# A change to a kernel

A Trainium2 kernel in raw Bass. Each change is traced through the code before it is run; then its result is given, and at the end why.

## The inputs

From the reference program:

~~~python
D_MODEL = 1024
BATCH = 1
SEQ = 128
DEPTH = 1
DEC_BATCH = 1
DEC_SEQ = 512
PAST_LEN = 128
GRID_W = 64
N_FOUR_GROUPS = 4
FOUR_GROUP = 128
FOUR_W = N_FOUR_GROUPS * FOUR_GROUP
N_HEADS = 4
HEAD_K = 128
HEAD_V = 128
HGRN_K_W = N_HEADS * HEAD_K
HGRN_V_W = N_HEADS * HEAD_V
D_FF = 2816
CHUNK = 32
N_MOD = 9
EPS = 1e-6
IN_COLS = FOUR_W + 3 * HGRN_K_W + 2 * HGRN_V_W + 2 * D_MODEL
kernel_name = "hybrid_fnet_hgrn2_macaron_diffusion_step"
_drawn_inputs = setup_inputs
def setup_inputs(seed: int = 0) -> dict:
    key = jax.random.key(seed)
    ks = jax.random.split(key, 17)
    n = jax.random.normal
    f32 = jnp.float32
    return {
        "x_prompt": n(ks[0], (BATCH, SEQ, D_MODEL), f32),
        "x_sample": n(ks[1], (DEC_BATCH, DEC_SEQ, D_MODEL), f32),
        "state_hgrn": 0.5 * n(ks[2], (DEC_BATCH, DEPTH, 2, N_HEADS, HEAD_K, HEAD_V), f32),
        "c": n(ks[3], (DEC_BATCH, D_MODEL), f32),
        "c_ctx": n(ks[4], (D_MODEL,), f32),
        "w_mod": 0.5 * D_MODEL ** -0.5 * n(ks[5], (DEPTH, D_MODEL, N_MOD * D_MODEL), f32),
        "b_mod": 0.01 * n(ks[6], (DEPTH, N_MOD * D_MODEL), f32),
        "norm_pre": 1.0 + 0.05 * n(ks[7], (DEPTH, 3, D_MODEL), f32),
        "norm_post": 1.0 + 0.05 * n(ks[8], (DEPTH, 3, D_MODEL), f32),
        "ffn_w_in": D_MODEL ** -0.5 * n(ks[9], (DEPTH, 2, D_MODEL, 2 * D_FF), f32),
        "ffn_w_out": D_FF ** -0.5 * n(ks[10], (DEPTH, 2, D_FF, D_MODEL), f32),
        "w_in": D_MODEL ** -0.5 * n(ks[11], (DEPTH, D_MODEL, IN_COLS), f32),
        "w_four": FOUR_W ** -0.5 * n(ks[12], (DEPTH, FOUR_W, D_MODEL), f32),
        "hgrn_gain": 1.0 + 0.05 * n(ks[13], (DEPTH, HGRN_V_W), f32),
        "w_hgrn": HGRN_V_W ** -0.5 * n(ks[14], (DEPTH, HGRN_V_W, D_MODEL), f32),
        "w_out": D_MODEL ** -0.5 * n(ks[15], (DEPTH, D_MODEL, D_MODEL), f32),
        "lb_logits": 0.5 * n(ks[16], (DEPTH + 1, 2, HGRN_K_W), f32),
    }
def setup_inputs(seed=0):
    import zlib
    import numpy as np
    out = dict(_drawn_inputs(seed))
    spreads = {}
    factors = {'state_hgrn': 8.0, 'norm_post': 3.451, 'hgrn_gain': 6.248}
    for name, (base, spread) in spreads.items():
        noise = np.random.default_rng([zlib.crc32(name.encode()), seed]).standard_normal(out[name].shape)
        drawn = base * np.exp(spread * noise) if base else spread * noise
        out[name] = __import__('jax').numpy.asarray(drawn.astype(out[name].dtype))
    for name, factor in factors.items():
        out[name] = (out[name] * factor).astype(out[name].dtype)
    return out
~~~

## The kernel

This version passes the check below. Parts that the changes do not touch are left out, as marked.

~~~python
import concourse.bass as bass
from concourse import mybir
P = 128
D = 1024
KT = D // P
CTX, LAT = 128, 512
T = CTX + LAT
HALF = T // 2
QT = T // 4
NCH = T // P
DFF = 2816
FT = DFF // P
NH = 4
NMOD = 9
EPS = 1e-6
TB = T * 4
WIDE = 512
W_IN_Q, W_IN_ZF, W_IN_ZB, W_IN_V, W_IN_G, W_IN_GA, W_IN_GB = 512, 1024, 1536, 2048, 2560, 3072, 4096
fp32 = mybir.dt.float32
fp32r = mybir.dt.float32r
u8 = mybir.dt.uint8
ACT = mybir.ActivationFunctionType
# ... lines 23 to 49 stand in the diff
MERGE += [("br", n) for n in range(EARLY_GATES)]
MERGE += [(kind, n) for n in range(EARLY_GATES, KT) for kind in ("ga", "gb", "br")]
MOD_EARLY = 4
MOD_LATE = NMOD * D // 512 - MOD_EARLY
MOD_LATE_FREE = MOD_LATE
KEYS = [(0, 0), (0, 1), (0, 2), (0, 3), (1, 0), (1, 2), (1, 3), (1, 4)]
HB = 33
NEAR = 5
NLAT = 8 * HB
NF = NLAT + CTX
def plan():
    base, buf, free, order, need, fresh = {}, [], [], [], [], []
    held, landed = {}, {}
    for name, count, ring, again in STAGES:
        base[name] = len(buf)
        for n in range(count):
            i = len(buf)
            s = ring[n % len(ring)]
            buf.append(s)
            if again:
                free.append(None)
                order.append(order[i - count])
                need.append(None)
            else:
                free.append(held.get(s, -1))
                if name in SEVENTHS:
                    order.append(None)
                else:
                    order.append(len(fresh))
                    fresh.append(i)
                two_loads = name[:2] in ("vu", "wo") or name[:3] == "out" or (name == "merge" and MERGE[n][0] == "br")
                landed[s] = landed.get(s, 0) + (32 if two_loads else 16)
                need.append(landed[s])
            held[s] = i
    base["end"] = len(buf)
    half = FT // 2
    for f in ("0", "1"):
        free[base[f"out{f}A"] + 3] = base[f"out{f}A"] - 1
        free[base[f"out{f}B"] + 1] = base[f"out{f}A"] + half + 5
        free[base[f"out{f}B"] + 2] = base[f"out{f}A"] + half + 9
    for n, k in ((0, 11), (2, 14), (4, 17), (6, 21), (7, 21)):
        free[base["vuA"] + n] = base["out0B"] + half + k // 2
# ... lines 92 to 101 stand in the diff
                       t_const, t_dft, t_mask, y_prompt, y_sample, new_state):
    BASE, BUF, FREE, ORDER, NEED, FRESH = plan()
    FIRST_LO = [(0, 0), (1, 0), (2, 0), (0, 1), (1, 1), (2, 1)]
    LO_DVE = [BASE["out0B"] + m for m in (3, 7, 10, 13, 17)]
    LO_DVE += [BASE["out1B"] + m for m in (3, 6, 9, 12, 15, 18, 20, 21)]
    top = [(nc.sbuf_base + 31) // 32 * 32]
    def place(name, shape, dtype, at=None):
        size = mybir.dt.size(dtype)
        for n in shape[1:]:
            size *= n
        if at is None:
            at = top[0]
            top[0] = (at + size + 31) // 32 * 32
        return nc.alloc_sbuf_tensor_at(name, shape, dtype, offset=at)
    XTOK = place("XTOK", [P, NCH, D], fp32)
    h_at = top[0]
    Hhi = place("Hhi", [P, KT, T], fp32r)
    Hlo = place("Hlo", [P, KT, T], fp32r)
    YB = place("YB", [P, KT, T], fp32, at=h_at)
    HL32 = place("HL32", [P, KT, T], fp32, at=h_at + KT * TB)
    mid_at = top[0]
    Mhi = place("Mhi", [P, FT, T], fp32r)
    Mlo = place("Mlo", [P, FT, T], fp32r)
    M32 = place("M32", [P, FT, T], fp32, at=mid_at)
    slab_at = [top[0] + 8192 * s for s in range(3)]
    top[0] += 3 * 8192
    TT = [place(f"TT{s}", [P, T], fp32) for s in (0, 1)]
    tt2_at = top[0]
    TT.append(place("TT2", [P, T], fp32))
    ident = place("ident", [P, P + 32], fp32)
    ones_d = place("ones_d", [P, 32], fp32)
    SEL = place("SEL", [P, 4, P], fp32)
    RQ = place("RQ", [P, QT], fp32)
    VA = place("VA", [P, 120], fp32)
    VB = place("VB", [P, 36], fp32)
    MV = place("MV", [P, NMOD * KT, 2], fp32)
    Avec = place("Avec", [P, 3, KT, 2], fp32)
    Gvec = place("Gvec", [P, 3, KT, 2], fp32)
    LB = place("LB", [P, 5, 8], fp32)
    ST = place("ST", [P, 8, NCH], fp32)
    spare = place("spare", [P, 4], fp32)
    near_mask = place("near_mask", [P, NEAR, 32], u8)
    GROW = place("GROW", [48, P], fp32)
    assert top[0] <= nc.sbuf_usable_end, (top[0], nc.sbuf_usable_end)
    def tile_at(n):
        return mid_at + n * TB
    def slab_buffer(name, at, row=P):
        step = KT * P * 4 if row == P else P * 4
        hi = place(f"{name}_hi", [P, KT, row], fp32r, at=at)
        lo = place(f"{name}_lo", [P, KT, row], fp32r, at=at + step)
        full = place(f"{name}_in", [P, KT, row], fp32, at=at + step)
        return hi[:, :, 0:P], lo[:, :, 0:P], full[:, :, 0:P]
    FIXED = [slab_buffer(f"W{s}", slab_at[s]) for s in range(3)]
    FIXED.append(slab_buffer("W3", h_at + KT * TB, T))
    FIXED += [slab_buffer(f"W{s}", tile_at(n), T) for s, n in ((4, FT + 4), (5, FT + 12))]
    KEPT = {
        "vuA": [slab_buffer(f"V{n}", tile_at(8) + 8192 * n) for n in range(5)],
        "woA": [slab_buffer(f"O{n}", at) for n, at in enumerate(
            (tile_at(20), tile_at(31), tile_at(31) + 8192, tile_at(24), tile_at(24) + 8192))],
        "in1A": [slab_buffer(f"I{n}", at) for n, at in enumerate(
# ... lines 162 to 167 stand in the diff
    RING = [(place(f"S_hi{n}", [P, KH, P], fp32r, at=ring_at + 4096 * n),
             place(f"S_lo{n}", [P, KH, P], fp32r, at=ring_at + 4096 * n + 2048),
             place(f"S_in{n}", [P, KH, P], fp32, at=ring_at + 4096 * n + 2048)) for n in range(4)]
    W = []
    for name, count, _, _ in STAGES:
        W += [FIXED[s] if s < 6 else EXTRA if s == 11 else SEVENTH if s == 12 else KEPT[name][s - 6] for s in BUF[len(W):len(W) + count]]
    JUNK = place("JUNK", [P, WIDE], fp32, at=tt2_at)
    DFTS = place("DFTS", [P, 512], fp32, at=tt2_at)
    XH = place("XH", [P, KT, T], fp32, at=tile_at(0))
    rowsA = place("rowsA", [120, P], fp32, at=tile_at(8))
    rowsB = place("rowsB", [36, P], fp32, at=tile_at(8) + 512)
    modrow = [place(f"modrow{r}", [P, 512], fp32, at=tile_at(8) + 1024 + 2048 * r) for r in range(2)]
    late_at = [tile_at(MOD_LATE_FREE), tile_at(FT + MOD_LATE_FREE)]
    early_at = late_at[0] + 16384 + 2 * 2048
    modw = [place(f"modw{s}", [P, KT, 512], fp32, at=at)
            for s, at in enumerate((h_at + KT * TB, early_at, early_at + 16384, early_at + 2 * 16384))]
    modl = [place(f"modl{s}", [P, KT, 512], fp32, at=late_at[s]) for s in (0, 1)]
    modrowl = place("modrowl", [P, 512], fp32, at=late_at[0] + 16384)
    S2 = place("S2", [P, KT, 62], fp32, at=late_at[0] + 16384 + 2048)
    VT = place("VT", [P, NCH, WIDE], fp32, at=tile_at(0))
    UT = place("UT", [P, NCH, WIDE], fp32, at=tile_at(4))
    QD = place("QD", [P, 2, 2, T], fp32, at=tile_at(8))
    KD = place("KD", [P, 2, 2, T], fp32, at=tile_at(12))
    FD = place("FD", [P, 2, 2, T], fp32, at=tile_at(16))
    GT = place("GT", [P, NH, T], fp32, at=tile_at(20))
    AT = place("AT", [P, T], fp32, at=tile_at(24))
    UM = place("UM", [P, 2, WIDE], fp32, at=tile_at(24))
    KX = [place(f"KX{n}", [P, T], fp32, at=tile_at(25 + n)) for n in range(2)]
    OSQ = place("OSQ", [P, T], fp32, at=tile_at(27))
    ATN = place("ATN", [P, NCH, 32], fp32, at=tile_at(27))
    KTOK = place("KTOK", [P, 8, P], fp32, at=tile_at(28))
# ... lines 199 to 244 left out
    def sem(name):
        if name not in sems:
            sems[name] = nc.alloc_semaphore(name)
        return sems[name]
# ... lines 249 to 252 left out
    OUT_A, OUT_B = ("out0A", "woA", "out1A"), ("out0B", "woB", "out1B")
# ... lines 254 to 265 left out
    def y_need(b, t, blk):
        grp = int(t > 2)
        if t in (2, 4):
            return slab_done, BASE[out_stage(b, grp)] + (blk + 1) * out_slabs(b)
# ... lines 270 to 276 left out
    def level_ap(tensor, hd, first, tokens, h):
        base = tensor[:, 0, hd % 2, first:first + tokens]
        return bass.AP(base.tensor, base.offset,
# ... lines 280 to 282 left out
    def ring_entries():
        s1, s2, s4, spare_one = 0, 1, 2, 3
        entries = []
        for _ in range(SEVEN):
# ... lines 287 to 293 left out
    def seven_slabs(f, p):
        i = BASE[SEVENTHS[f]] + 2 * p
# ... lines 296 to 303 left out
    def _(sp):
        sp.dma_start(XTOK[:, 0, :], x_prompt[0]).then_inc(sem("x_in0"), 16)
        for t in range(1, NCH):
            sp.dma_start(XTOK[:, t, :], x_sample[0, (t - 1) * P:t * P, :]).then_inc(sem(f"x_in{t}"), 16)
        wm = w_mod[0].rearrange("(k p) n -> p k n", p=P)
        def load_early_mod(i):
            n = MOD_ROUNDS[i // 2][i % 2]
            sp.dma_start(modw[i][:, :, :], wm[:, :, n * 512:(n + 1) * 512]).then_inc(sem(f"modw_in{i}"), 16)
        def load(i, k0, kn, src):
            if FREE[i] >= 0:
                sp.wait_ge(slab_done, FREE[i] + 1)
            sp.dma_start(W[i][2][:, k0:k0 + kn, :], src).then_inc(raw_full[BUF[i]], 16)
        def load_wide(i, w, k, first_col):
            if FREE[i] >= 0:
                sp.wait_ge(slab_done, FREE[i] + 1)
            s = BUF[i]
            for kk in range(2):
                sp.dma_start(W[i][2][:, 4 * kk:4 * kk + 4, :],
                             w[:, k + kk, first_col:first_col + WIDE].rearrange("p (b c) -> p b c", c=P))\
                    .then_inc(raw_full[s], 16)
        def load_mod(i):
            s = int(i == 1)
            sp.dma_start(modl[s][:, :, :], wm[:, :, (MOD_EARLY + i) * 512:(MOD_EARLY + i + 1) * 512])\
                .then_inc(sem(f"modl_in{s}"), 16)
        def load_pair(first, w, j):
            load(first, 0, KT, w[:, :, j * P:(j + 1) * P])
            load(first + 1, 0, KT, w[:, :, DFF + j * P:DFF + (j + 1) * P])
        def load_gains(b):
            sp.wait_ge(sem("g_out"), 16)
            sp.wait_ge(slab_done, BASE[OUT_A[b]] + (0 if b == 1 else 1))
            for cnd in range(2):
                src = bass.AP(g_rows.tensor, g_rows.offset + (16 * b + cnd) * P, [[0, P], [2 * P, KT], [1, P]])
                sp.dma_start(gains_of(cnd), src).then_inc(sem("g_in"), 16)
            if b == 0:
                sp.dma_start(YB[:, 0:7, tile_cols(4)], t_mask).then_inc(sem("mask_in"), 16)
        def load_out(b, grp, w):
            i = BASE[out_stage(b, grp)]
            n = out_slabs(b)
            for m in range(2 * n):
                if grp == 0 and m == (4 if b == 1 else 8):
                    load_gains(b)
                load_wide(i + m, w, 2 * (m % n), m // n * WIDE)
        w0 = ffn_w_in[0, 0].rearrange("(k p) n -> p k n", p=P)
        def load_in0(n):
            first_col = n // 2 * P + n % 2 * DFF
            load(n, 0, KT, w0[:, :, first_col:first_col + P])
        load_early_mod(0)
        load_early_mod(1)
        for n in range(3):
            load_in0(n)
        load_early_mod(2)
        load_early_mod(3)
        load_in0(3)
        load_mod(0)
        sp.wait_ge(sem("mod_mm"), MOD_EARLY)
        load_mod(1)
# ... lines 360 to 373 stand in the diff
        load_out(0, 0, wo0)
        load_out(0, 1, wo0)
        wi = w_in[0].rearrange("(k p) n -> p k n", p=P)
        for m in range(8):
            load_wide(BASE["vuA"] + m, wi, 2 * (m % 4), (W_IN_V, 0)[m // 4])
        sp.wait_ge(sem("y_ss"), y_seq(0, 4, 1) + 1)
        sp.dma_start(DFTS[:, :], t_dft[:, 0:512]).then_inc(sem("dft_in"), 16)
        sp.dma_start(DFTL[:, :, :], t_dft[:, 512:512 + 8 * 512].rearrange("p (a b) -> p a b", b=512))\
            .then_inc(sem("dft_in"), 16)
        for hd in range(NH):
            for m, first_col in enumerate((W_IN_Q, W_IN_ZF, W_IN_ZB, W_IN_G)):
                at = first_col + hd * P
                load(BASE["heads"] + 4 * hd + m, 0, KT, wi[:, :, at:at + P])
        w4 = w_four[0].rearrange("(k p) n -> p k n", p=P)
        wh = w_hgrn[0].rearrange("(k p) n -> p k n", p=P)
        for m, (kind, n) in enumerate(MERGE):
            i = BASE["merge"] + m
            cols = slice(n * P, (n + 1) * P)
            if kind == "br":
                load(i, 0, NH, w4[:, :, cols])
                load(i, NH, NH, wh[:, :, cols])
            else:
                at = n * P + (W_IN_GA if kind == "ga" else W_IN_GB)
                load(i, 0, KT, wi[:, :, at:at + P])
        wo = w_out[0].rearrange("(k p) n -> p k n", p=P)
        load_out(1, 0, wo)
        w1 = ffn_w_in[0, 1].rearrange("(k p) n -> p k n", p=P)
        for j in range(EARLY_PAIRS):
            load_pair(BASE["in1A"] + 2 * j, w1, j)
        for j in range(EARLY_PAIRS, FT):
            load_pair(BASE["in1s"] + 2 * (j - EARLY_PAIRS), w1, j)
        wo1 = ffn_w_out[0, 1].rearrange("(k p) n -> p k n", p=P)
        load_out(2, 0, wo1)
        load_out(2, 1, wo1)
        for t in range(NCH - 1):
            sp.wait_ge(sem("x_new"), 2 * NCH + t + 1)
            dst = y_prompt[0] if t == 0 else y_sample[0, (t - 1) * P:t * P, :]
            sp.dma_start(dst, XTOK[:, t, :]).then_inc(sem("y_out"), 16)
        for half in range(2):
            cols = slice(half * WIDE, half * WIDE + WIDE)
            sp.wait_ge(sem("x_last"), half + 1)
            sp.dma_start(y_sample[0, 3 * P:4 * P, cols], XTOK[:, 4, cols]).then_inc(sem("y_out"), 16)
        sp.wait_ge(sem("y_out"), 16 * (NCH + 1))
    @block.gpsimd
    def _(pool):
        def subtract(i, k0, k1):
            hi, lo, full = W[i]
            return nc.gpsimd.tensor_tensor(lo[:, k0:k1, :], full[:, k0:k1, :], hi[:, k0:k1, :].bitcast(fp32),
                                           ALU.subtract)
        for i, half in FIRST_LO:
            pool.wait_ge(hi_done, i + 1)
            if half == 0 and i:
                pool.wait_ge(sem("h0_ready"), (1, KT // 2)[i - 1])
            subtract(i, 4 * half, 4 * half + 4).then_inc(sem("first_lo"), 1)
        def low(hi, lo, full):
            return nc.gpsimd.tensor_tensor(lo, full, hi.bitcast(fp32), ALU.subtract)
        def token_lows(f):
            for n, x in enumerate((T2, T1, T4)):
                pool.wait_ge(sem("t_hi"), 3 * f + n + 1)
                low(*(y[:, :, :] for y in x)).then_inc(sem("t_lo"), 1)
        def seven_low(f, p):
            _, gate, value = seven_slabs(f, p)
            s1, _, s4 = S_AT[p]
            p += f * SEVEN
            pool.wait_ge(sem("s_made"), 4 * p + 3)
            pool.wait_ge(sem("seven_hi"), 7 * p + 1)
            low(*(x[:, 0:KH, :] for x in gate)).then_inc(sem("seven_lo"), 1)
            pool.wait_ge(sem("seven_hi"), 7 * p + 4)
            low(*(x[:, :, :] for x in s1)).then_inc(sem("seven_lo"), 1)
            pool.wait_ge(sem("seven_hi"), 7 * p + 5)
            low(*(x[:, 0:KH, :] for x in value)).then_inc(sem("seven_lo"), 1)
            pool.wait_ge(sem("seven_hi"), 7 * p + 6)
            low(*(x[:, KH:KT, :] for x in value)).then_inc(sem("seven_lo"), 1)
            pool.wait_ge(sem("seven_hi"), 7 * p + 7)
            low(*(x[:, :, :] for x in s4)).then_inc(sem("seven_lo"), 1)
# ... lines 449 to 456 stand in the diff
            step = 2 if BASE["heads"] <= i < BASE["merge"] + 2 * EARLY_GATES else 4
            pool.wait_ge(hi_done, n + 1)
            for k in range(0, KT, step):
                m = subtract(i, k, k + step)
            m.then_inc(lo_done, 1)
    @block.tensor
    def _(pe):
        mm = nc.tensor.matmul
        def passes(i, hi, lo):
            return enumerate(((W[i][0], hi), (W[i][0], lo), (W[i][1], hi)))
        def slab_ready(i):
            n = ORDER[i]
            if FRESH[n] in LO_DVE:
                pe.wait_ge(sem("lo_dve"), LO_DVE.index(FRESH[n]) + 1)
            else:
                pe.wait_ge(lo_done, n + 1 - 3 - sum(1 for i in LO_DVE if i < FRESH[n]))
        def slab(i, outs, x, spans, k_of=range(KT), lead=True, tail=True):
            for n, k in enumerate(k_of):
                hi, lo = x[n]
                for a, (w, src) in passes(i, hi, lo):
                    for out, (c0, c1) in zip(outs, spans):
                        m = mm(out[:, 0:c1 - c0], w[:, k, :], src[:, c0:c1],
                               start=lead and n == 0 and a == 0, stop=tail and n == len(x) - 1 and a == 2)
            return m
        SPAN2 = ((0, HALF), (HALF, T))
        def both(n):
            return PP[n][:, 0, :], PP[n][:, 1, :]
        h_tiles = [(Hhi[:, k, :], Hlo[:, k, :]) for k in range(KT)]
        def wide(i, hi, lo, k, tiles, bank_of, lead, tail, done=None, used_up=True):
            slab_ready(i)
            for t in tiles:
# ... lines 488 to 516 left out
        def mod_slab(w, i, first=False):
# ... lines 518 to 521 left out
            m.then_inc(sem("mod_mm"), 1)
# ... lines 523 to 567 left out
        def out_group(b, grp, hi, lo, ready):
            i = BASE[out_stage(b, grp)]
# ... lines 570 to 581 left out
        def last_slabs():
            n = out_slabs(2)
            for t in GROUP[1]:
                for m in range(2 * n - LAST, 2 * n):
                    wide(BASE["out1B"] + m, Mlo, Mhi, 2 * (m % n), (t,), lambda t: y_bank(2, t, 1), False,
                         m == 2 * n - 1, "y_done" if t == 3 else None, t == 4)
        def mixer_out():
            i, n = BASE["woA"], KT // 2
# ... lines 590 to 602 left out
            i = BASE["woB"]
# ... lines 604 to 612 left out
        def out_banks_free(b, grp, blk):
            if b != 1:
                n = (b // 2 + 1) * SEVEN
# ... lines 616 to 649 left out
        def seven_products(f, p):
# ... lines 651 to 654 left out
            p += f * SEVEN
            back = p - f
            pe.wait_ge(sem("seven_lo"), 5 * p + 1)
            if second and f:
                pe.wait_ge(sem("hid_ready"), 3 * EARLY_PAIRS)
# ... lines 660 to 663 left out
            if first:
                pe.wait_ge(sem("t_lo"), 3 * f + 1)
                pe.wait_ge(sem("hid_ready"), (1 + f) * EARLY_PAIRS)
# ... lines 667 to 711 left out
        def late_mods(n):
            if n in MOD_AFTER:
                late_mod(MOD_AFTER.index(n))
# ... lines 715 to 725 left out
        for j in range(1, EARLY_PAIRS):
# ... lines 727 to 740 left out
        last_mod = MOD_LATE - len(MOD_AFTER) - 1
        for p in range(SEVEN):
            seven_products(0, p)
            if p <= last_mod:
                late_mod(len(MOD_AFTER) + p)
# ... lines 746 to 753 left out
        for grp, stage in enumerate(("vuA", "vuB")):
            for m in range(8):
# ... lines 756 to 765 left out
                wide(BASE[stage] + m, Hhi, Hlo, k, GROUP[grp], lambda t: at + t, m % 4 == 0, m % 4 == 3)
                if grp == 0 and m in (3, 5):
                    to_features(0, {3: 3, 5: 4}[m])
        heads = BASE["heads"]
# ... lines 770 to 905 left out
        merge = BASE["merge"]
# ... lines 907 to 953 left out
        for j in range(EARLY_PAIRS):
# ... lines 955 to 957 left out
            for u in range(2):
                i = BASE["in1A"] + 2 * j + u
# ... lines 960 to 963 left out
                elif j > 1:
                    pe.wait_ge(sem("hid_ready" if u else "gate_ready"), EARLY_PAIRS + j - 1)
# ... lines 966 to 969 left out
        for j in range(EARLY_PAIRS):
            for u in range(2):
                i = BASE["in1B"] + 2 * j + u
                slab_ready(i)
                if j > 1:
                    pe.wait_ge(sem("hid_ready" if u else "gate_ready"), 2 * EARLY_PAIRS + j - 1)
                slab(i, (bank(early_bank(1, j, u)),), h_tiles, (G_COLS[1],)).then_inc(slab_done, 1)
        for p in range(SEVEN):
# ... lines 978 to 982 left out
    def _(act):
# ... lines 984 to 1027 left out
        def mod_rows(slabs, rows):
            act.wait_ge(sem("mod_mm"), slabs)
# ... lines 1030 to 1041 left out
        mod_rows(MOD_EARLY, modrow[1])
# ... lines 1043 to 1076 left out
        def out_group(b, grp):
            i = BASE[out_stage(b, grp)]
# ... lines 1079 to 1081 left out
            for m in range(2 * n if (b, grp) != (2, 1) else 2 * n - LAST):
# ... lines 1083 to 1086 left out
                if b != 1 and grp == 0:
                    for j in range(EARLY_PAIRS + 2 * m + 2, min(FT, EARLY_PAIRS + 2 * m + 4)):
# ... lines 1089 to 1097 left out
        def whole_high(f, j):
            if j < EARLY_PAIRS:
                act.wait_ge(sem("hid_ready"), (1 + 2 * f) * EARLY_PAIRS)
                act.wait_ge(sem("product"), 5 * (f + 1) * SEVEN - 3)
            else:
                act.wait_ge(sem("product"), 5 * (f + 1) * SEVEN)
                act.wait_ge(sem("hid_a"), f * SEVEN + j - EARLY_PAIRS + 1)
                act.wait_ge(sem("hid_b"), f * SEVEN + j - EARLY_PAIRS + 1)
# ... lines 1106 to 1118 left out
        def mixer_boundary():
            i = BASE["woA"]
# ... lines 1121 to 1142 left out
            i = BASE["woB"]
# ... lines 1144 to 1169 left out
        def late_rows(p):
            last_mod = MOD_LATE - len(MOD_AFTER) - 1
            if p == last_mod + 1:
                mod_rows(MOD_EARLY + MOD_LATE, modrowl)
# ... lines 1174 to 1183 left out
        def value_highs(f, p):
            i, _, value = seven_slabs(f, p)
            s1, s2, s4 = S_AT[p]
            p += f * SEVEN
# ... lines 1188 to 1200 left out
        def second_gate(f, p):
            act.wait_ge(sem("c12_done"), f * SEVEN + p + 1)
            A(seven_banks(f, p)[2], A_C12, ACT.Silu).then_inc(sem("gate_b"), 1)
        def seven_gates(f):
            act.wait_ge(slab_done, BASE[SEVENTHS[f]])
            A(T3[0], T3_IN[f][:, :, :], ACT.Copy).then_inc(sem("t3_hi"), 1)
            for p in range(SEVEN):
                i, _, _ = seven_slabs(f, p)
                x = seven_banks(f, p)[0]
                n = f * SEVEN + p
                if p:
                    second_gate(f, p - 1)
                    act.wait_ge(sem("u3_done"), n)
                else:
                    act.wait_ge(sem("hid_ready"), (1 + 2 * f) * EARLY_PAIRS)
                act.wait_ge(sem("product"), 5 * n + 1)
                A(A_P1, x, ACT.Copy).then_inc(sem("p1_copied"), 1)
                if p + 1 < SEVEN:
                    gate_highs(f, p + 1)
                    value_highs(f, p + 1)
                else:
                    for j in range(EARLY_PAIRS):
                        whole_high(f, j)
                if f == 0:
                    late_rows(p)
                act.wait_ge(slab_done, i + 1)
                A(x, x, ACT.Silu).then_inc(sem("gate_a"), 1)
                if p + 2 >= SEVEN:
                    after_slab(i)
                    after_slab(i + 1)
            second_gate(f, SEVEN - 1)
            for j in range(EARLY_PAIRS, EARLY_PAIRS + 2):
                whole_high(f, j)
        for j in range(EARLY_PAIRS):
            after_slab(2 * j)
            gate_out(j, (two(TT[0][:, :]), halves(2 if j == 1 else 0)))
            if j == 1:
# ... lines 1238 to 1244 stand in the diff
        act.wait_ge(sem("g_out"), 16)
        out_group(0, 0)
        out_group(0, 1)
        for grp, stage in enumerate(("vuA", "vuB")):
            for m in range(8):
                after_slab(BASE[stage] + m)
                if grp == 0:
                    second_steps(0, m)
                if m % 4 == 3:
                    blk = m // 4
                    at = (0, 3)[blk] if grp == 0 else (0, 2)[blk] - 3
                    for t in GROUP[grp]:
                        A((VT, UT)[blk][:, t, :], bank(at + t), ACT.Copy).then_inc(sem("vu_out"), 1)
        heads = BASE["heads"]
        def evac_slab(h, m):
            i = heads + 4 * h + m
            act.wait_ge(slab_done, i + 1)
            if m == 1:
                if h:
                    act.wait_ge(sem("tt1_free"), h)
            elif 3 * h + (m + 1) // 2:
                act.wait_ge(sem("tt0_free"), 3 * h + (m + 1) // 2)
            A(two(TT[m % 2 if m < 3 else 0][:, :]), halves(m % 2 if m < 3 else 0), ACT.Sigmoid)\
                .then_inc(sem("t_ready"), 1)
            after_slab(i)
        def level_keys(hd, lev):
            if lev == 1:
                act.wait_ge(sem("ks_ready"), hd + 1)
                if hd:
                    act.wait_ge(sem("lev_mm"), 8 * hd)
            else:
# ... lines 1276 to 1345 left out
        merge = BASE["merge"]
# ... lines 1347 to 1372 left out
            gate_sigmoid(m, n, pr)
        for g in range(NH):
            y_high(g)
        token_keys(last)
        context_states(last)
        gate_sigmoid(3, 1, 1)
        output_square(last)
        output_std(last)
        for hd in range(NH - 1):
            o_high(hd)
        gate_sigmoid(4, 2, 0)
        o_high(last)
        gate_sigmoid(5, 2, 1)
        for m, (kind, n) in enumerate(MERGE):
            if m < 2 * EARLY_GATES:
                continue
            if kind == "br":
                after_slab(merge + m)
                merged_hi(n)
            else:
                gate_sigmoid(m, n, int(kind == "gb"))
        mixer_boundary()
        for stage, grp in (("in1A", 0), ("in1B", 1)):
            c0, c1 = G_COLS[grp]
            for j in range(EARLY_PAIRS):
                n = (1 + grp) * EARLY_PAIRS + j
                after_slab(BASE[stage] + 2 * j)
                gate_out(n, (TT[0][:, c0:c1], bank(early_bank(grp, j, 0))[:, 0:c1 - c0]))
                if (grp, j) == (0, 0):
                    h_high_half(1, 4)
                    h_hi(1, 4)
                if (grp, j) == (1, 0):
# ... lines 1405 to 1411 stand in the diff
        out_group(2, 1)
    @block.vector
    def _(dve):
        V = nc.vector
        chain = [0]
        def link(ins):
            chain[0] += 1
            ins.then_inc(sem("dve_chain"), 1)
            dve.wait_ge(sem("dve_chain"), chain[0])
        V.memset(S2[:, :, :], 0.0).then_inc(sem("s2_zero"), 1)
        V.memset(ones_d[:, :], 1.0 / D).then_inc(sem("ones_set"), 1)
        link(V.memset(SEL[:, :, :], 0.0))
        for q in range(4):
            m = V.memset(SEL[32 * q:32 * q + 32, q, :], 1.0 / 32)
        m.then_inc(sem("ones_set"), 1)
        dve.wait_ge(sem("vec_evac"), 2)
        link(V.tensor_tensor(LB[:, 0, :], VB[:, 4:12], VB[:, 12:20], ALU.max))
        link(V.tensor_tensor(LB[:, 1, :], VB[:, 4:12], LB[:, 0, :], ALU.subtract))
        V.tensor_tensor(LB[:, 2, :], VB[:, 12:20], LB[:, 0, :], ALU.subtract).then_inc(sem("lb_max"), 1)
        dve.wait_ge(sem("x0_sd"), 1)
        V.reciprocal(ST[:, 7, :], ST[:, 6, :]).then_inc(sem("x0_r"), 1)
        for t in range(NCH):
            dve.wait_ge(sem("x0_T"), t + 1)
            V.tensor_copy(XH[:, :, tile_cols(t)], quads(flat(t % 3))).then_inc(sem("x0_feat"), 1)
        def mod_vectors(block_at, slabs):
            t0, step = 4 * slabs[0], 4 * (slabs[1] - slabs[0])
            span = slice(t0, 4 * slabs[-1] + 4)
            def groups(ap):
                return bass.AP(ap.tensor, ap.offset, [ap.ap[0], [step * ap.ap[1][0], len(slabs)], [ap.ap[1][0], 4]])
            for cnd in range(2):
                sums = PP[3][:, 1, block_at:block_at + P].rearrange("p (q i c) -> p i q c", q=4, c=2)
                link(V.tensor_tensor(groups(MV[:, span, cnd]), sums[:, 0:len(slabs), :, cnd], groups(VA[:, span]),
# ... lines 1444 to 1516 left out
        def slab_low(stage, m):
            i = BASE[stage] + m
# ... lines 1519 to 1577 left out
        def token_combinations(f):
            if f:
                dve.wait_ge(sem("h_lo"), 2 * NCH)
                dve.wait_ge(sem("h_hi"), 2 * NCH)
            else:
                dve.wait_ge(sem("h0_ready"), KT)
            t3, bsum = T3_IN[f], BSUM[f]
            whole(0, 0, bsum)
            link(whole(0, HALF, t3))
            V.tensor_tensor(T1[2][:, :, :], t3[:, :, :], bsum[:, :, :], ALU.subtract).then_inc(sem("t_made"), 1)
            dve.wait_ge(sem("t_made"), 4 * f + 1)
            link(whole(KH, HALF, bsum))
            V.tensor_tensor(T2[2][:, :, :], bsum[:, :, :], T1[2][:, :, :], ALU.subtract).then_inc(sem("t_made"), 1)
            V.tensor_tensor(t3[:, :, :], bsum[:, :, :], t3[:, :, :], ALU.subtract).then_inc(sem("t_made"), 1)
            dve.wait_ge(sem("t_made"), 4 * f + 3)
            link(whole(KH, 0, bsum))
            V.tensor_tensor(T4[2][:, :, :], T2[2][:, :, :], bsum[:, :, :], ALU.subtract).then_inc(sem("t_made"), 1)
        def first_sums(f, p):
# ... lines 1596 to 1598 left out
            p += f * SEVEN
# ... lines 1600 to 1608 left out
        def last_sum(f, p):
            i, gate, _ = seven_slabs(f, p)
            _, s2, s4 = S_AT[p]
            p += f * SEVEN
# ... lines 1613 to 1617 left out
        def lows(f, p):
            _, gate, _ = seven_slabs(f, p)
            s2 = S_AT[p][1]
            p += f * SEVEN
            dve.wait_ge(sem("s_made"), 4 * p + 4)
            dve.wait_ge(sem("seven_hi"), 7 * p + 3)
            V.tensor_tensor(s2[1][:, :, :], s2[2][:, :, :], s2[0][:, :, :].bitcast(fp32), ALU.subtract)\
                .then_inc(sem("seven_lo_dve"), 1)
            hi, lo, full = (y[:, KH:KT, :] for y in gate)
            V.tensor_tensor(lo, full, hi.bitcast(fp32), ALU.subtract).then_inc(sem("seven_lo_dve"), 1)
        def c12(f, p):
            z, n = seven_banks(f, p)[2], f * SEVEN + p
# ... lines 1630 to 1634 left out
        def hidden_b(f, p):
            z, n = seven_banks(f, p)[2], f * SEVEN + p
            dve.wait_ge(sem("gate_b"), n + 1)
            dve.wait_ge(sem("c22_done"), n + 1)
            V.tensor_tensor(M32[:, EARLY_PAIRS + p, HALF:T], z, A_C22, ALU.mult).then_inc(sem("hid_b"), 1)
# ... lines 1640 to 1643 left out
        def late_vectors():
            dve.wait_ge(sem("mod_fold"), 3)
            mod_vectors(2 * P, range(MOD_EARLY, MOD_EARLY + MOD_LATE))
# ... lines 1647 to 1650 left out
        def seven_sums(f):
            dve.wait_ge(sem("t3_hi"), f + 1)
            V.tensor_tensor(T3[1], T3_IN[f][:, :, :], T3[0].bitcast(fp32), ALU.subtract).then_inc(sem("t3_lo"), 1)
            for p in range(SEVEN):
                i, _, _ = seven_slabs(f, p)
                x, y, z, v = seven_banks(f, p)
                n = f * SEVEN + p
# ... lines 1658 to 1666 left out
                if p + 1 < SEVEN:
# ... lines 1668 to 1671 left out
                dve.wait_ge(sem("product"), 5 * n + 4)
                if n:
                    dve.wait_ge(sem("c21_done"), n)
                V.tensor_tensor(A_U3, A_P1, y, ALU.add).then_inc(sem("u3_done"), 1)
                dve.wait_ge(sem("u3_done"), n + 1)
                if n:
                    dve.wait_ge(sem("hid_b"), n)
                V.tensor_tensor(A_C22, A_U3, z, ALU.add).then_inc(sem("c22_done"), 1)
                if p + 1 < SEVEN:
                    lows(f, p + 1)
                else:
                    whole_low(f, 1)
                    whole_low(f, 2)
                dve.wait_ge(slab_done, i + 2)
                if n:
                    dve.wait_ge(sem("hid_a"), n)
                V.tensor_tensor(A_C21, A_U3, v, ALU.subtract).then_inc(sem("c21_done"), 1)
                dve.wait_ge(sem("gate_a"), n + 1)
                dve.wait_ge(sem("c21_done"), n + 1)
                V.tensor_tensor(M32[:, EARLY_PAIRS + p, 0:HALF], x, A_C21, ALU.mult).then_inc(sem("hid_a"), 1)
                if f == 0 and p == MOD_LATE - len(MOD_AFTER) + 1:
                    late_vectors()
            for j in range(3, EARLY_PAIRS):
                whole_low(f, j)
            c12(f, SEVEN - 1)
            hidden_b(f, SEVEN - 1)
            for j in range(EARLY_PAIRS, FT):
                whole_low(f, j)
        for j in range(EARLY_PAIRS):
            dve.wait_ge(slab_done, 2 * j + 2)
            dve.wait_ge(sem("gate_ready"), j + 1)
# ... lines 1703 to 1709 stand in the diff
        seven_sums(0)
        dve.wait_ge(sem("mask_in"), 16)
        for q in range(4):
            part = slice(32 * q, 32 * q + 32)
            m = V.tensor_copy(near_mask[part, :, :], YB[part, 0:NEAR, 4 * P + 32 * q:4 * P + 32 * q + 32])
        link(m)
        first_group(0)
        x_scale(0, 3)
        x_scale(0, 4)
        h_affine(0, 3)
        h_low(0, 3)
        h_affine(0, 4)
        h_low(0, 4)
        def mix_tiles():
            dve.wait_ge(sem("vu_out"), 10)
            for a in range(2):
                V.tensor_tensor(UM[:, a, :], UT[:, 1 + a, :], UT[:, 3 + a, :], ALU.add)
                m = V.tensor_tensor(UT[:, 3 + a, :], UT[:, 1 + a, :], UT[:, 3 + a, :], ALU.subtract)
            link(m)
            V.tensor_tensor(UT[:, 1, :], UM[:, 0, :], UM[:, 1, :], ALU.add)
            V.tensor_tensor(UT[:, 2, :], UM[:, 0, :], UM[:, 1, :], ALU.subtract).then_inc(sem("u_mixed"), 1)
        mix_tiles()
        def blocks(tensor, hd, array, h, side):
            return tensor[:, array, hd % 2, :].rearrange("p (b c) -> p b c", c=2 * h)[:, :, side * h:(side + 1) * h]
        def totals(hd, array, h, side):
            ap = blocks(FD, hd, array, h, side)[:, :, 0:1]
            return ap.to_broadcast([P, T // (2 * h), h]) if h > 1 else ap
        def gated(h, m, dst):
            dve.wait_ge(sem("t_ready"), 4 * h + m + 1)
            if m == 0 and h >= 2:
                dve.wait_ge(sem("o_mm"), h - 1)
# ... lines 1741 to 1893 left out
        for m, (kind, n) in enumerate(MERGE):
# ... lines 1895 to 1897 left out
            dve.wait_ge(slab_done, BASE["merge"] + m + 1)
# ... lines 1899 to 1906 left out
                dve.wait_ge(sem("mg_done"), n)
            V.tensor_tensor(TT[2][:, :], a[:, :], b[:, :], ALU.add).then_inc(sem("mg_ready"), 1)
            dve.wait_ge(sem("mg_hi"), n + 1)
            V.tensor_tensor(MGlo[:, n, :], TT[2][:, :], MGhi[:, n, :].bitcast(fp32), ALU.subtract)\
                .then_inc(sem("mg_done"), 1)
        for t in GROUP[0]:
            y_gain(1, t, 0)
        for t in range(NCH):
            if t > 2:
                y_gain(1, t, 0)
            if t == 4:
                h_affine(1, 3)
                h_low(1, 3)
            y_gain(1, t, 1)
            y_sum(1, t)
            x_add(1, t)
            if t == 3:
                h_affine(1, 2)
            x_scale(1, t)
            if t in (1, 2):
                h_affine(1, t - 1)
            if t in (1, 2, 3):
                h_low(1, t - 1)
        def early_hidden(grp, j):
            c0, c1 = G_COLS[grp]
            dve.wait_ge(slab_done, BASE[("in1A", "in1B")[grp]] + 2 * j + 2)
            n = (1 + grp) * EARLY_PAIRS + j
            dve.wait_ge(sem("gate_ready"), n + 1)
            V.tensor_tensor(M32[:, j, c0:c1], TT[0][:, c0:c1], bank(early_bank(grp, j, 1))[:, 0:c1 - c0], ALU.mult)\
                .then_inc(sem("hid_ready"), 1)
        early_hidden(0, 0)
# ... lines 1938 to 1953 stand in the diff
_INS = ["x_prompt", "x_sample", "state_hgrn", "c", "c_ctx", "w_mod", "b_mod", "norm_pre", "norm_post", "ffn_w_in",
        "ffn_w_out", "w_in", "w_four", "hgrn_gain", "w_hgrn", "w_out", "lb_logits"]
_OUTS = [(1, 128, 1024), (1, 512, 1024), (1, 1, 2, 4, 128, 128)]
def _tables():
    import numpy as np
    n = np.arange(P)
    const = np.zeros((P, P + 32), np.float32)
    const[n, n] = 1.0
    const[n, P + n % 32] = 1.0
    turn = 2 * np.pi * (np.outer(n, n) % P) / P
    t = np.arange(LAT)
    row, col = t // 64, t % 64
    turn_lat = 2 * np.pi * ((8 * (row[:, None] * row[None, :] % 8) + col[:, None] * col[None, :] % 64) % 64) / 64
    lat = [f(turn_lat).reshape(4, P, LAT).transpose(1, 0, 2).reshape(P, 4 * LAT) / 256 for f in (np.cos, np.sin)]
    dft = np.concatenate([np.cos(turn), -np.sin(turn), np.cos(turn) / P, np.sin(turn) / P] + lat, axis=1)
    x = n[:, None] ^ n[None, :]
    mask = np.stack([(x >> k) == 1 for k in range(7)], axis=1)
    return {"t_const": const, "t_dft": dft.astype(np.float32), "t_mask": mask.astype(np.float32)}
def kernel(**inputs):
    import numpy as _np
    import concourse.bacc as _bacc
    from concourse import mybir as _mybir
    from concourse.bass_utils import run_bass_kernel_spmd as _run
    nc = _bacc.Bacc("TRN2", target_bir_lowering=False, num_devices=1)
    arrays, args = {}, []
    feed = [(name, _np.ascontiguousarray(inputs[name])) for name in _INS] + list(_tables().items())
    for name, a in feed:
        arrays[f"in_{name}"] = a
        args.append(nc.dram_tensor(f"in_{name}", a.shape, _mybir.dt.from_np(a.dtype), kind="ExternalInput").ap())
    for i, shape in enumerate(_OUTS):
        args.append(nc.dram_tensor(f"out_{i}", shape, _mybir.dt.float32, kind="ExternalOutput").ap())
    hybrid_step_kernel(nc, *args)
    r = _run(nc, [arrays], core_ids=[0])
    return tuple(r.results[0][f"out_{i}"] for i in range(len(_OUTS)))
~~~

## The check

Each version is built for the chip and then run in the instruction-level simulator with its race detector on. The run must end, and the outputs must be finite and agree with the reference within bounds. A version can fail by a data race, a semaphore race, a deadlock, NaN or inf, wrong values, a read of memory that it has not written, or a refusal by the build. The simulator fills memory that was never written with NaN and refuses most reads of bytes that still belong to an earlier tile. The race detector takes semaphore waits and drains, with what follows from them, as order. Queue order serves between TensorE's matmuls and transposes, except in the row-tile case below; on another engine it does not order a compute instruction's write after an earlier compute instruction's read, whatever the distance. It also counts as data races, when nothing orders them, two engines on one PSUM bank and 32-partition quadrant, reads included; two matmuls from different row tiles of one tiling mode into one bank and quadrant; and two Pool instructions in which different Q7 cores both read or both write the same 16 partitions, the cores being counted from each operand's start partition. A wait on an engine's compute instruction covers its earlier compute instructions. Most reads of SBUF or PSUM bytes last written under another tensor's name are refused, padding included.

## Change 1, to the kernel above

~~~diff
--- before.py
+++ after.py
@@ -23,27 +23,27 @@
 ALU = mybir.AluOpType
 GROUP = ((0, 1, 2), (3, 4))
 G_COLS = ((0, 384), (384, 640))
-EARLY_PAIRS = 4
+EARLY_PAIRS = 3
 SEVEN = FT - EARLY_PAIRS
 KH = KT // 2
 SEVENTHS = ("in0s", "in1s")
 KEEP = [6, 7, 8, 9, 10]
 STAGES = [
-    ("in0", 2 * EARLY_PAIRS, [0, 1, 2, 11, 0, 1, 2, 0], False),
-    ("in0s", 2 * SEVEN, [12, 1, 2, 0], False),
+    ("in0", 2 * EARLY_PAIRS, [0, 1, 2, 11, 0, 1], False),
+    ("in0s", 2 * SEVEN, [12, 2, 0, 1], False),
     ("out0A", FT, [1, 2, 0, 3], False), ("out0B", FT, [0, 4, 5, 1, 2], False),
     ("vuA", 8, [6, 1, 7, 2, 8, 0, 9, 10], False), ("vuB", 8, [6, 1, 7, 2, 8, 0, 9, 10], True),
     ("heads", 4 * NH, [1, 2, 0], False),
     ("merge", 3 * KT, [2, 0, 1], False),
     ("woA", KT, KEEP[:3] + [2, 0, 1] + KEEP[3:], False),
     ("woB", KT, KEEP[:3] + [2, 0, 1] + KEEP[3:], True),
-    ("in1A", 2 * EARLY_PAIRS, KEEP[:2] + [2, 0, 1] + KEEP[2:], False),
-    ("in1B", 2 * EARLY_PAIRS, KEEP[:2] + [2, 0, 1] + KEEP[2:], True),
-    ("in1s", 2 * SEVEN, [12, 2, 0, 1], False),
+    ("in1A", 2 * EARLY_PAIRS, KEEP[:2] + [2, 0, 1] + KEEP[2:3], False),
+    ("in1B", 2 * EARLY_PAIRS, KEEP[:2] + [2, 0, 1] + KEEP[2:3], True),
+    ("in1s", 2 * SEVEN, [12, 9] + [2, 0, 1, 12] * SEVEN, False),
     ("out1A", FT, [2, 0, 1, 3], False), ("out1B", FT, [1, 4, 5, 2, 0], False),
 ]
 MOD_ROUNDS = ((0, 2), (1, 3))
-MOD_AFTER = [2, 3, 5, 7]
+MOD_AFTER = [2, 3, 5]
 EARLY_GATES = 3
 LAST = 3
 MERGE = [(kind, n) for n in range(EARLY_GATES) for kind in ("ga", "gb")]
@@ -92,10 +92,11 @@
     branch = base["merge"] + MERGE.index(("br", 3))
     for n, after in ((0, branch), (1, branch), (2, branch), (6, base["woA"] - 1), (7, base["woA"] - 1)):
         free[base["woA"] + n] = after
-    for n, after in ((0, base["woA"]), (1, base["woA"] + 1)) + tuple((n, base["in1A"] - 1) for n in (5, 6, 7)):
+    for n, after in ((0, base["woA"]), (1, base["woA"] + 1)) + ((5, base["in1A"] - 1),):
         free[base["in1A"] + n] = after
-    free[base["in0s"]] = 4
+    free[base["in0s"]] = 3
     free[base["in1s"]] = base["in1A"] - 1
+    free[base["in1s"] + 1] = base["in1A"] - 1
     return base, buf, free, order, need, fresh
 def hybrid_step_kernel(nc, x_prompt, x_sample, state_hgrn, c, c_ctx, w_mod, b_mod, norm_pre, norm_post,
                        ffn_w_in, ffn_w_out, w_in, w_four, hgrn_gain, w_hgrn, w_out, lb_logits,
@@ -162,6 +163,7 @@
             (tile_at(16), tile_at(38), tile_at(4), tile_at(4) + 8192, tile_at(4) + 2 * 8192))],
     }
     EXTRA = slab_buffer("W11", tile_at(14) - 8192)
+    KEPT["in1s"] = KEPT["in1A"]
     KEPT.update({"vuB": KEPT["vuA"], "woB": KEPT["woA"], "in1B": KEPT["in1A"]})
     SEVENTH = slab_buffer("W12", tile_at(34))
     ring_at = tile_at(34) + 8192
@@ -360,14 +362,17 @@
         def next_mod(i):
             sp.wait_ge(sem("mod_mm"), MOD_EARLY + (1 if i == 2 else i))
             load_mod(i)
-        for n in (4, 5, 6):
+        for n in (4, 5):
             load_in0(n)
         next_mod(2)
-        load_in0(7)
-        for p in range(SEVEN):
+        j = EARLY_PAIRS
+        load(BASE["in0s"] + 1, 0, KT, w0[:, :, DFF + j * P:DFF + (j + 1) * P])
+        sp.wait_ge(sem("mod_mm"), MOD_EARLY + 2)
+        load(BASE["in0s"], 0, KT, w0[:, :, j * P:(j + 1) * P])
+        next_mod(3)
+        for p in range(1, SEVEN):
             j = EARLY_PAIRS + p
-            load(BASE["in0s"] + 2 * p, 0, KT, w0[:, :, j * P:(j + 1) * P])
-            load(BASE["in0s"] + 2 * p + 1, 0, KT, w0[:, :, DFF + j * P:DFF + (j + 1) * P])
+            load_pair(BASE["in0s"] + 2 * p, w0, j)
             if 3 + p < MOD_LATE:
                 next_mod(3 + p)
         wo0 = ffn_w_out[0, 0].rearrange("(k p) n -> p k n", p=P)
@@ -449,8 +454,8 @@
         for n, i in enumerate(FRESH):
             if n < 3 or i in LO_DVE:
                 continue
-            if i in (6, BASE["out1A"]):
-                token_lows(int(i != 6))
+            if i in (BASE["out0A"], BASE["out1A"]):
+                token_lows(int(i == BASE["out1A"]))
             if i in (BASE["out0A"], BASE["out1A"]):
                 for p in range(SEVEN):
                     seven_low(int(i == BASE["out1A"]), p)
@@ -1238,7 +1243,6 @@
                 token_highs(0)
             if j == 2:
                 gate_highs(0, 0)
-            if j == 3:
                 value_highs(0, 0)
             after_slab(2 * j + 1)
         seven_gates(0)
@@ -1405,7 +1409,6 @@
                     token_highs(1)
                 if (grp, j) == (1, 1):
                     gate_highs(1, 0)
-                if (grp, j) == (1, 2):
                     value_highs(1, 0)
         seven_gates(1)
         out_group(2, 0)
@@ -1703,7 +1706,7 @@
             V.tensor_tensor(two(M32[:, j, :]), two(TT[0][:, :]), halves(1), ALU.mult).then_inc(sem("hid_ready"), 1)
             if j == 0:
                 token_combinations(0)
-            if j == 2:
+            if j == 1:
                 first_sums(0, 0)
                 last_sum(0, 0)
                 lows(0, 0)
@@ -1938,16 +1941,14 @@
         h_affine(1, 4)
         h_low(1, 4)
         early_hidden(0, 1)
+        token_combinations(1)
         early_hidden(0, 2)
-        token_combinations(1)
-        early_hidden(0, 3)
         early_hidden(1, 0)
-        early_hidden(1, 1)
         first_sums(1, 0)
         last_sum(1, 0)
+        early_hidden(1, 1)
+        lows(1, 0)
         early_hidden(1, 2)
-        lows(1, 0)
-        early_hidden(1, 3)
         seven_sums(1)
         first_group(2)
     block_cm.__exit__(None, None, None)
~~~

### Trace

1. Hunks in order.
- `EARLY_PAIRS` goes 4 to 3, so `SEVEN` goes 18 to 19.
- Rings of `in0`, `in0s`, `in1A`, `in1B` and `in1s` change. `MOD_AFTER` drops to three entries.
- `FREE` overrides change for `in1A`, `in0s` (3) and `in1s` + 1.
- `KEPT["in1s"]` gives slot 9 a buffer.
- SP loads the value slab of `in0s`, waits `mod_mm`, loads its gate slab, then calls `next_mod(3)`.
- Pool's `token_lows(0)` moves to `out0A`.
- ACT's `value_highs(f, 0)` moves one pair earlier.
- DVE's `first_sums(0, 0)` follows j = 1; in f = 1 `token_combinations`, the sums and `lows` move.

2. Slab numbering. `in0` has 6 entries and `in0s` has 38, so `out0A` still begins at 44. `in1A` and `in1B` have 6 each, `in1s` 38. The fresh list becomes 0 to 5, then 44 onward. `token_lows(int(i == BASE["out1A"]))` gives f = 0 at 44 and f = 1 at `out1A`, so each runs once. The old test on `i == 6` would never match a fresh slab now, and it is gone.

3. First loads. Slots 0, 1, 2, 11, 0, 1 hold slabs 0 to 5; slab 4 waits for slab 0, slab 5 for slab 1. Slab 7 is in slot 2 and `load` waits `slab_done` 3. Slab 6 is in slot 12 and waits `slab_done` 4. Slots 2 and 12 have separate `raw_full` semaphores, so loading 7 before 6 leaves each `NEED` right: slot 2 reaches 32 at slab 7, slot 12 reaches 16 at slab 6.

4. Does slot 12 overwrite live modulation weights? In tiles of 2560 bytes, W12 covers 34 to 37.2, and `modl[1]` covers 36 to 42.4. `modl[1]` is read by late modulation 1. `sp.wait_ge(sem("mod_mm"), MOD_EARLY + 2)` stands before the gate load, so the read is complete. Slab 7 is in a fixed slot outside that region.

5. Does SP wait in a circle? `next_mod(2)` needs `mod_mm` 5, from the modulation tied to slab 2. The next wait needs 6, tied to slab 3, whose load precedes it. `next_mod(3)` needs 7, tied to slab 5, also already loaded, with `modl` 2 loaded. At p = 1, slabs 8 and 9 use slots 0 and 1, freed by 4 and 5, then `next_mod(4)` needs 8, the modulation after product group 0, whose slabs 6 and 7 are loaded. The last is p = 10 with `next_mod(13)`. On TensorE `last_mod` is 14 - 3 - 1 = 10, giving modulations 3 to 13. The sets match. The bodies around `late_mods` are left out.

6. Modulation space. `modl[0]` starts at tile 14. Hidden tile 14 is written at p = 11, behind products issued after modulation 13 at p = 10. `late_rows` copies the last modulation rows at p = 11 and `late_vectors` fires at p = 12. `modrowl` and `S2` lie in tiles 20.4 to 22, reached by p = 17. This closes.

7. Ring of sums at f = 0. The S buffers cover tiles 37.2 to 43.6 and overlap `modl[1]`. DVE now reaches `first_sums(0, 0)` after `slab_done` 4 instead of 6. `slab_done` 4 does not by itself cover late modulation 1. Any wait on slab 6's raw data does, because SP loads it only after `mod_mm` 6. A wait only on slab 7 would not, since that load is issued earlier. The waits of `first_sums` are left out, so which stands before the first sum's write is not shown. This stays a possible race, not a shown one.

8. ACT and DVE at f = 0. DVE increments `hid_ready` to 2, then makes the sums, then `lows` waits `seven_hi` 3. ACT at j = 2 can pass `gate_out(2)` once `hid_ready` is 2 and slab 4 is done, then runs `gate_highs` and `value_highs`. Neither needs DVE's j = 2 product. Slabs 4 and 5 do not need slabs 6 or 7. No circle appears in the printed waits.

9. Conversion order before `out0A`. The last `in0s` slabs use slots 0, 1, 12, 2, while `out0A` starts 1, 2, 0, 3, with frees 35, 37, 34 and 37 within the stage. If `after_slab` matched each free exactly, slab +2 would be awaited too early. But the unchanged plan already has `out0B` + 0 free at `out0A` + 18 and `out0B` + 1 free at + 16, with SP loading in order. Exact matching would stop there as well, so a slab-order rule is implied. `after_slab` itself is left out. Under such a rule +0 follows 35, and +1, +2, +3 follow 37, all covered by `p + 2 >= SEVEN`.

10. The `in1` plan. `in1A` uses slots 6, 7, 2, 0, 1, 8. Slot 8 is tiles 4 to 7.2. `in1s` + 1 uses slot 9, tiles 7.2 to 10.4, freed at `in1A` - 1, the same release the old slab there had. `NEED` on slot 9 is 32 + 32 + 16 = 80, matching the loads. The ring then runs (12, 9), (2, 0), (1, 12), (2, 0), so slot 12 at + 5 waits for + 0. It ends 2, 0, 1, 12, in the order that `out1A` takes 2, 0, 1.

11. Overwrites at f = 1. Hidden tile 4 is written at p = 1, after `in1B` + 5 was consumed. Hidden tile 7 is written at p = 4, after p = 0's products. Slot 7 at tiles 38 to 41.2 meets the S ring. `early_hidden(1, 0)` waits `slab_done` at `BASE["in1B"] + 2`, so `in1B` + 1 has been read before `first_sums(1, 0)`. That move closes.

12. DVE and ACT at f = 1. After hidden (1, 0), DVE makes the sums; ACT's gate for (1, 1) needs only that hidden. `gate_highs` and `value_highs` follow, DVE computes hidden (1, 1), and `lows` finds its highs. `token_combinations(1)` waits `h_lo` and `h_hi` at 2 * NCH; ACT's last `h_hi` is at (0, 0). TensorE's slabs for (0, 2) do not wait for it.

13. Tail. `whole_low` for 1 and 2 stays, `range(3, EARLY_PAIRS)` is empty, and `range(EARLY_PAIRS, FT)` starts at 3, so none is missed. ACT covers tiles 0 to 2, 3 and 4, then 5 onward in `out_group`, reaching 21 at m = 8, ahead of each slab m reading tiles 2m and 2m + 1.

14. Forecast. No shown fault is certain. The riskiest access is the first S-ring write over `modl[1]`, closed if DVE awaits slab 6, which SP holds behind `sp.wait_ge(sem("mod_mm"), MOD_EARLY + 2)`. A data race there is the main alternative. A pass is expected.

Verdict before the run: it passes the check (chance of passing: 68 in 100).

### Result

The version passed the check. It also gave the right result on a Trainium2 chip.

## Why change 1 passed

A near version deadlocked:

~~~text
DeadlockException: Deadlock detected!
simulate(): machine quiescent with 13 timeline(s) still parked — deadlock:
  Core 0: PE waits for PL, PL waits for DVE, DVE waits for PE.
  Core 0: PE is stuck at I-2345 (EventSemaphore, just before kernel.py:646): t_lo (Sem142) is 0 and must be >= 1. PL I-1456 (TensorTensor, kernel.py:434) would add 1, but comes 354 instructions after I-911, where PL is stuck; 2 more instructions would add to it.
  Core 0: PL is stuck at I-911 (EventSemaphore, just before kernel.py:434): s_made (Sem138) is 4 and must be >= 7. DVE I-13713 (TensorTensor, kernel.py:1606) would add 1, but comes 2 instructions after I-13710, where DVE is stuck; 147 more instructions would
~~~

From that version to this one:

~~~diff
--- before.py
+++ after.py
@@ -455,6 +455,6 @@
             if n < 3 or i in LO_DVE:
                 continue
-            if i in (6, BASE["out1A"]):
-                token_lows(int(i != 6))
+            if i in (BASE["out0A"], BASE["out1A"]):
+                token_lows(int(i == BASE["out1A"]))
             if i in (BASE["out0A"], BASE["out1A"]):
                 for p in range(SEVEN):
~~~

The easiest place to break was Pool's call of `token_lows(0)`. With `EARLY_PAIRS = 3`, `in0` is slabs 0 to 5 and slab 6 belongs to `in0s`. `plan()` gives a stage in `SEVENTHS` `order.append(None)`, so 6 is never in `FRESH`, and the loop goes from 5 to `BASE["out0A"]` = 44. The test `i in (BASE["out0A"], BASE["out1A"])` runs `token_lows(0)` at 44, just before the `seven_low(0, p)` loop.

The near version kept `if i in (6, BASE["out1A"])`, which matches only `out1A`. TensorE waits `pe.wait_ge(sem("t_lo"), 3 * f + 1)`, here 1, and the message shows `t_lo` at 0. Pool's only three increments are those of `token_lows(1)`: I-1456 and "2 more", 354 instructions after I-911. Pool stands in `seven_low(0, 1)`, which needs `s_made` 4 * 1 + 3 = 7 and sees 4. DVE, which would raise it, waits for PE, likely on a product. That closes the circle.

The deciding rule comes from the code: an event keyed to a slab number inside the loop over `FRESH` fires only if that slab is in `FRESH`. In the earlier kernel `in0` had 8 slabs, so 6 was fresh. The simulator's pass shows these waits are met there; the chip result is a separate run.

The trace in hindsight. Step 2 decided it: it finds that `i == 6` "would never match a fresh slab now" and that the new test runs each call once. It does not follow the missing call to TensorE's `t_lo` wait, and step 14 names the S ring as the riskiest access instead. Steps 5, 7 and 9 rest in part on left-out bodies: `late_mod`, `first_sums` and `after_slab`, the last with an inferred rule. The pass settles the doubt of step 7 for the simulator: no race was found for the first sums over `modl[1]`, though which wait orders them is not printed. It also settles that the waits of steps 5 and 9 are met.

To carry over. When a constant moves the stage boundaries of a slab plan, check every literal slab number in a loop over the plan's list: whether it is still in that list, and which engine waits on what its branch signals.
